# A change to a kernel

A Trainium2 kernel in Tile. Each change is traced through the code before it is run; then its result is given, and at the end why.

## The inputs

From the reference program:

~~~python
D_MODEL = 2048
BATCH = 1
SEQ = 256
DEPTH = 1
GRID_W = 64
CTX_LEN = 256
HEAD_DIM = 128
N_HEADS = D_MODEL // HEAD_DIM
N_KV_HEADS = N_HEADS // 4
WINDOW = 128
BLOCK = 128
C_CONV = D_MODEL
CONV_K = 31
FFN_HIDDEN = -(-8 * D_MODEL // (3 * 256)) * 256
ROPE_BASE = 10000.0
ALPHA = (2.0 * DEPTH) ** 0.25
BETA = (8.0 * DEPTH) ** -0.25
EPS = 1e-6
NEG_INF = -1e30
Q_COLS = N_HEADS * HEAD_DIM
KV_COLS = N_KV_HEADS * HEAD_DIM
OFF_K = Q_COLS
OFF_V = OFF_K + KV_COLS
OFF_GLU = OFF_V + KV_COLS
OFF_GATE = OFF_GLU + 2 * C_CONV
IN_COLS = OFF_GATE + 2 * D_MODEL
kernel_name = 'hybrid_gqa_conformer_dit_layer'
_first_inputs = setup_inputs
_narrow_inputs = setup_inputs
~~~

The reference program's inputs, by name, type and shape:

~~~text
x: float32 [1, 256, 2048]
c: float32 [1, 2048]
ctx: float32 [1, 256, 2048]
c_ctx: float32 [2048]
w_mod: float32 [1, 2048, 12288]
b_mod: float32 [1, 12288]
w_in: float32 [1, 2048, 11264]
attn_sink: float32 [1, 16]
conv_w: float32 [1, 31, 2048]
conv_b: float32 [1, 2048]
conv_norm_g: float32 [1, 2048]
conv_norm_b: float32 [1, 2048]
w_attn_proj: float32 [1, 2048, 2048]
w_conv_proj: float32 [1, 2048, 2048]
w_out: float32 [1, 2048, 2048]
ln1_g: float32 [1, 2048]
ln1_b: float32 [1, 2048]
w_ffn_in: float32 [1, 2048, 11264]
w_ffn_out: float32 [1, 5632, 2048]
ln2_g: float32 [1, 2048]
ln2_b: float32 [1, 2048]
~~~

## The kernel

This version passes the check below. Parts that the changes do not touch are left out, as marked.

~~~python
from contextlib import ExitStack
import numpy as np
import concourse.bass as bass
import concourse.tile as tile
from concourse import mybir
from concourse._compat import with_exitstack
F32 = mybir.dt.float32
F32R = mybir.dt.float32r
AF = mybir.ActivationFunctionType
OP = mybir.AluOpType
AX = mybir.AxisListType
ET = mybir.EngineType
PSUM = bass.MemoryType.PSUM
P = 128
SEQ = 256
D = 2048
KT = D // P
H = 16
HKV = 4
G = H // HKV
DH = 128
FF = 5632
NF = FF // P
TAPS = 31
PAD = TAPS // 2
GRID_W = 64
ALPHA = 2.0 ** 0.25
EPS = 1e-6
NEG = -1e30
SCALE = DH ** -0.5
OFF_K = H * DH
OFF_V = OFF_K + HKV * DH
OFF_A = OFF_V + HKV * DH
OFF_GT = OFF_A + D
OFF_GA = OFF_GT + D
OFF_GC = OFF_GA + D
LOADS, HEAD_LOADS = 4, 5
RAWS = 3
SPLITS, HEAD_SPLITS = 2, 3
URGENT = 2000
PIECES = {0: (3, 2, 2, 1, 0), 1: (1, 1, 2, 1, 1), 7: (3, 2, 1, 0, 0)}
BUDGET = (3.1, 2.9, 3.1, 3.1)
EXTRA = 0.9
ROWS = (60, 35, 0, 45, 50, 70, 60, 25)
ROW_GAP = 2
G1_PE_ROWS = 8
Z_GAP = 4
LATE = 5
LAST_COLS = ((0, 512), (512, 256), (768, 256))
OUT_COLS = (((0, 1024), (1024, 1024)), ((0, 512), (512, 512), (1024, 512), (1536, 256), (1792, 256)))
SLACK = 64
WS_SHIFT, AS_SHIFT, HC_SHIFT, FO_SHIFT = 32, 32, 16, 16
SCHED = {ET.PE, ET.SP, ET.DVE}
# ... lines 54 to 76 left out
def layer(ctx, tc, x, c, cx, c_ctx, w_mod, b_mod, w_in, attn_sink, conv_w, conv_b, conv_norm_g, conv_norm_b,
          w_attn_proj, w_conv_proj, w_out, ln1_g, ln1_b, w_ffn_in, w_ffn_out, ln2_g, ln2_b, consts, out):
    nc = tc.nc
    pe, act, dve, sp = nc.tensor, nc.scalar, nc.vector, nc.sync
    cp = ctx.enter_context(tc.tile_pool(name="cp", bufs=1))
    sb = ctx.enter_context(tc.tile_pool(name="sb", bufs=1))
    pp = ctx.enter_context(tc.tile_pool(name="pp", bufs=1, space=PSUM))
    ctx.enter_context(tc.manual_schedule(engines={ET.PE, ET.SP}))
    def t16(shape, name, dt=F32):
        return sb.tile(shape, dt, name=name, tag="t16", bufs=7)
    def t8(shape, name, dt=F32):
        return sb.tile(shape, dt, name=name, tag="t8", bufs=2)
    def sg(name, shape=(P, 512), dt=F32):
        return sb.tile(list(shape), dt, name=name, tag="sg", bufs=6)
    def small(n, name):
        return sb.tile([P, n], F32, name=name, tag="small" + name, bufs=2)
    def mm(name):
        return pp.tile([P, 512], F32, name=name, tag="mm", bufs=4)
    def aux(name):
        return pp.tile([P, 512], F32, name=name, tag="aux", bufs=2)
    def big(name):
        return pp.tile([P, 2, 512], F32, name=name, tag="big", bufs=1)
    def copy(o, i):
        act.activation(o, i, AF.Copy)
    def hi_lo(hi, lo, src):
        act.activation(hi, src, AF.Copy)
        dve.tensor_sub(lo, src, hi.bitcast(F32))
    cst = cp.tile([P, 1026], F32, name="cst")
    ident = cst[:, 0:128]
    ones = cst[:, 896:1024]
    sel = cst[:, 1024:1026]
    rope_c = cst[:, 128:384].rearrange("p (t d) -> p t d", t=2)
    rope_s = cst[:, 384:640].rearrange("p (t d) -> p t d", t=2)
    masks = cst[:, 640:896].rearrange("p (t d) -> p t d", t=2)
    v1 = cp.tile([P, P], F32, name="v1")
    rows = lambda a: a.rearrange("o (k f) -> (o k) f", f=P)
    cc = cp.tile([32, P], F32, name="cc")
    sp.dma_start(cc[0:16], rows(c))
    sp.dma_start(cc[16:32], rows(c_ctx))
    sp.dma_start(cst[:, 0:128], consts[:, 0:128])
    act.dma_start(cst[:, 128:1026], consts[:, 128:1026])
    nsink = cp.tile([P, H], F32, name="nsink")
    sink = cp.tile([P, H], F32, name="sink")
    act.dma_start(v1[0:32], rows(b_mod[:, 0:2 * D]))
    vT = cp.tile([P, 112], F32, name="vT")
    cwT = cp.tile([P, 496], F32, name="cwT")
    csil = cp.tile([P, KT, 32], F32, name="csil")
    ones_d = cp.tile([P, P], F32, name="ones_d")
    shv = cp.tile([P, KT, 2], F32, name="shv")
    scv = cp.tile([P, KT, 2], F32, name="scv")
    mvx = cp.tile([P, 2, 2], F32, name="mvx")
    rsx = cp.tile([P, 2], F32, name="rsx")
    mvc = cp.tile([P, 2, 2], F32, name="mvc")
    rsc = cp.tile([P, 2], F32, name="rsc")
    mod2 = cp.tile([P, 2, KT], F32, name="mod2")
    AB = cp.tile([P, 2, KT], F32, name="AB")
    conv_bT, cn_gT, cn_bT, ln1_gT, ln1_bT = (vT[:, 32 + 16 * i:48 + 16 * i] for i in range(5))
    def root(a, b, var):
        dve.tensor_scalar(a, var, EPS, None, op0=OP.add)
        act.activation(b, a, AF.Sqrt)
    def newton(r, a, b):
        dve.reciprocal(r, b)
        dve.tensor_tensor(b, r, r, OP.mult)
        dve.scalar_tensor_tensor(b, a, -0.5, b, OP.mult, OP.mult)
        dve.scalar_tensor_tensor(r, b, 1.5, r, OP.add, OP.mult)
    units = []
    now = [0, False]
    later = {}
    def defer(f, cost, half=0, d=1):
        if now[1]:
            later.setdefault((now[0] + d, half), []).append((f, cost))
        else:
            f()
    def run_later(half):
        t = 0
        for f, cost in later.pop((now[0], half), ()):
            f()
            t += cost
        return t
    class Unit:
        pass
    def unit(kind, src, work, post=None, shape=(P, 4, 512)):
        u = Unit()
        u.kind, u.src, u.work, u.post, u.shape = kind, src, work, post, list(shape)
        u.after, u.fill, u.extra, u.keep, u.direct, u.shift = [], None, 0.0, False, False, 0
        units.append(u)
        return u
    def wsrc(w, k0, c0, nk=4, ncol=512):
        return w[k0 * P:(k0 + nk) * P, c0:c0 + ncol].rearrange("(k p) n -> p k n", p=P)
    def emit_load(u, i):
        if u.kind in ("call", "f"):
            u.src()
            return
        h = u.shape[1] // 2
        u.raw = []
        for n in range(2):
            raw = sb.tile([P, h, u.shape[2]], F32, name=f"raw{i}{n}", tag="raw", bufs=2 * RAWS)
            sp.dma_start(raw, u.src[:, h * n:h * n + h])
            u.raw.append(raw)
    def emit_split(u, i, half, defer_lo=False):
        nk, nc_ = u.shape[1:]
        h = max(1, nk // 2)
        a = h * half
        if half == 0:
            u.hi, u.lo = [], []
            if u.keep:
                u.both = t16([P, 2, nk, nc_], f"hl{i}", F32R)
        if u.keep:
            hi, lo = u.both[:, 0, a:a + h], u.both[:, 1, a:a + h]
        else:
            hi, lo = (sb.tile([P, h * nc_ + SLACK], F32R, name=f"{n}{i}_{a}", tag="w" + n, bufs=2 * SPLITS)
                      [:, u.shift:u.shift + h * nc_].rearrange("p (k c) -> p k c", k=h) for n in ("hi", "lo"))
        u.hi += [hi[:, k] for k in range(h)]
        u.lo += [lo[:, k] for k in range(h)]
        src = u.raw[half]
        with tc.high_priority(offset=URGENT):
            act.activation(hi, src, AF.Copy)
            if defer_lo:
                return lambda: dve.tensor_sub(lo, src, hi.bitcast(F32))
            dve.tensor_sub(lo, src, hi.bitcast(F32))
    def spread(v):
        return v.rearrange("p (b a c) -> p a b c", a=4, c=4)
    def mm_as(ps, xh, xl, k0, u, first, last, toks=(0, 1), nk=4, cols=None):
        for ki in range(nk):
            for i, t in enumerate(toks):
                ts = slice(P * t, P * t + P)
                a, b = xh[:, k0 + ki, ts], xl[:, k0 + ki, ts]
                f, l = first and ki == 0, last and ki == nk - 1
                outs = [(ps[i], slice(0, 512))] if cols is None else \
                    [(ps[i][n], slice(512 * j, 512 * j + 512)) for n, j in enumerate(cols)]
                outs = [[spread(v) for v in (o, u.hi[ki][:, js], u.lo[ki][:, js])] for o, js in outs]
                for o, wh, wl in outs:
                    pe.matmul(o, a, wh, start=f, stop=False, skip_group_check=True)
                    pe.matmul(o, a, wl, start=False, stop=False, skip_group_check=True)
                for o, wh, wl in outs:
                    pe.matmul(o, b, wh, start=False, stop=l, skip_group_check=True)
    def mm_ws(ps, xh, xl, k0, u, first, last):
        for ct, ki in [(ct, ki) for a in (0, 2) for ct in range(4) for ki in (a, a + 1)]:
            cs = slice(P * ct, P * ct + P)
            o = ps[ct // 2][:, 256 * (ct % 2):256 * (ct % 2) + 256]
            k, l = k0 + ki, last and ki == 3
            pe.matmul(o, u.hi[ki][:, cs], xh[:, k, :], start=first and ki == 0 and ct % 2 == 0, stop=False,
                      skip_group_check=True)
            pe.matmul(o, u.hi[ki][:, cs], xl[:, k, :], start=False, stop=False, skip_group_check=True)
            pe.matmul(o, u.lo[ki][:, cs], xh[:, k, :], start=False, stop=l, skip_group_check=True)
    def chunk(lst, mul, w, c0, x2, post, name, rate=0, late=False):
        st = {}
        held = []
        for q in range(4):
            def work(u, q=q):
                if q == 0 and not u.direct:
                    st["ps"] = [mm(f"{name}{i}") for i in range(2)]
                if u.direct:
                    st["ps"] = env["direct"]
                elif not late:
                    mul(st["ps"], x2[0], x2[1], 4 * q, u, q == 0, q == 3)
                else:
                    held.append(u)
                    mul([st["ps"][0]], x2[0], x2[1], 4 * q, u, q == 0, q == 3, (0,))
                if late and q == 3:
                    post(st["ps"], 0)
                    for n, i in enumerate((2, 3, 0, 1)):
                        mul([st["ps"][1]], x2[0], x2[1], 4 * i, held[i], n == 0, n == 3, (1,))
                        if n == 1:
                            ln1_turn(0, 0)
                            ln1_turn(0, 1)
                            ln1_finish(0, 0)
                            low = split_next()
                            ln1_finish(0, 1)
                            low.pop(0)()
                            env["low"] = low
                    ffn_first(0)
                    ln1_turn(0, 2)
                    post(st["ps"], 1)
            u = unit("w", wsrc(w, 4 * q, c0), work, (lambda: post(st["ps"])) if q == 3 and not late else None)
            u.keep = late and q < 2
            u.shift = WS_SHIFT if mul is mm_ws else AS_SHIFT
            lst.append(u)
            add_rows(rate)
    class Lazy:
        def __init__(self):
            self.v = [None, None]
        def __getitem__(self, i):
            return self.v[i]
    hT, aT, yT, mT, h2T = (Lazy() for _ in range(5))
    env = {}
    def load_x(src, name):
        xt = t16([P, 2, D], name)
        for t in range(2):
            sp.dma_start(xt[:, t, :], src[P * t:P * t + P, :])
        env[name] = xt
    class Norm:
        def __init__(self, name, mv, r):
            self.name, self.mv, self.r = name, mv, r
            self.x = env[name]
            self.st = sb.tile([P, 2, 4, 6], F32, name="st" + name, tag="st", bufs=2)
            self.tm = small(4, "rs")
        def stats(self, t, qs_=range(4)):
            for q in qs_:
                dve.bn_stats(self.st[:, t, q, :], self.x[:, t, 512 * q:512 * (q + 1)])
        def root(self, t):
            a, b = self.tm[:, 2 * t:2 * t + 1], self.tm[:, 2 * t + 1:2 * t + 2]
            dve.bn_aggr(self.mv[:, t, :], self.st[:, t])
            root(a, b, self.mv[:, t, 1:2])
        def norm(self, t):
            a, b, r = self.tm[:, 2 * t:2 * t + 1], self.tm[:, 2 * t + 1:2 * t + 2], self.r[:, t:t + 1]
            newton(r, a, b)
            for h in range(2):
                hs = slice(D // 2 * h, D // 2 * h + D // 2)
                dve.tensor_scalar(self.x[:, t, hs], self.x[:, t, hs], self.mv[:, t, 0:1], r,
                                  op0=OP.subtract, op1=OP.mult)
        def turn(self, t):
            if t == 0:
                env[self.name + "T"] = t16([P, KT, SEQ], self.name + "T")
            for q in range(4):
                ps = mm(f"{self.name}t{t}{q}")
                for i in range(4):
                    k = 4 * q + i
                    pe.transpose(ps[:, P * i:P * i + P], self.x[:, t, P * k:P * k + P], ident)
                act.activation(env[self.name + "T"][:, 4 * q:4 * q + 4, P * t:P * t + P],
                               ps.rearrange("p (k s) -> p k s", k=4), AF.Copy)
    def norm_x():
        nx, nc_ = env["nx"], env["nc"] = Norm("x", mvx, rsx), Norm("ctx", mvc, rsc)
        nx.stats(0)
        nx.root(0)
        nx.norm(0)
        nx.turn(0)
        nx.stats(1)
        nx.root(1)
        nc_.stats(0, (0,))
        nx.norm(1)
        nx.turn(1)
        nc_.stats(0, (1, 2, 3))
        nc_.root(0)
        nc_.stats(1)
        nc_.norm(0)
        nc_.root(1)
        nc_.norm(1)
    def turn_ctx():
        env["nc"].turn(0)
        env["nc"].turn(1)
        vectors2()
    def vectors():
        ps = aux("cps")
        pe.transpose(ps[:, 0:32], cc, ident[0:32, 0:32])
        dve.memset(csil, 0.0)
        act.activation(csil[:, :, 0:2], ps[:, 0:32].rearrange("p (s k) -> p k s", s=2), AF.Silu)
    def vectors2():
        ps = mm("vps")
        pe.transpose(ps[:, 0:32], v1[0:32], ident[0:32, 0:32])
        dve.tensor_copy(vT[:, 0:32], ps[:, 0:32])
    def load_vectors():
        v2 = env["v2"] = sb.tile([P, 4, P], F32, name="v2", tag="sg", bufs=6)
        cw_rows = conv_w.rearrange("t (k f) -> (t k) f", f=P)
        for i, a in enumerate((conv_b, conv_norm_g, conv_norm_b, ln1_g, ln1_b)):
            act.dma_start(v1[16 * i:16 * i + 16], rows(a))
        act.dma_start(v2[:, 0:3, :], cw_rows[0:384].rearrange("(i p) f -> p i f", p=P))
        act.dma_start(v2[0:112, 3, :], cw_rows[384:496])
        act.dma_start(sink, bass.AP(tensor=attn_sink.tensor, offset=attn_sink.offset, ap=[[0, P], [1, H]]))
    def vectors3():
        ps = aux("vps3")
        pe.transpose(ps[:, 0:80], v1[0:80], ident[0:80, 0:80])
        dve.tensor_copy(vT[:, 32:112], ps[:, 0:80])
    def vectors4():
        v2 = env["v2"]
        ps = aux("vps2")
        for i in range(4):
            n = 128 if i < 3 else 112
            pe.transpose(ps[:, P * i:P * i + n], v2[0:n, i, :], ident[0:n, 0:n])
        dve.tensor_copy(cwT, ps[:, 0:496])
        dve.tensor_scalar(nsink, sink, -1.0, None, op0=OP.mult)
        dve.tensor_scalar(ones_d, ones, 1.0 / D, None, op0=OP.mult)
    def mod_head(k0, kind):
        st = {}
        c0 = (0, D)[kind] + P * k0
        def load(q):
            if f"wm{kind}" not in env:
                env[f"wm{kind}"] = t16([P, KT, 2 * P], f"wm{kind}")
            st["w"] = env[f"wm{kind}"]
            sp.dma_start(st["w"][:, 8 * q:8 * q + 8, :], wsrc(w_mod, 8 * q, c0, 8, 2 * P))
        def evac():
            st["a"] = sg(f"moda{k0}{kind}", (P, 2 * P))
            act.activation(st["a"], st["ps"][:, 0:2 * P], AF.Copy)
        def reduce():
            ps = aux(f"modr{k0}{kind}")
            for i in range(2):
                pe.matmul(ps[:, 2 * i:2 * i + 2], st["a"][:, P * i:P * i + P], sel, start=i == 0, stop=i == 1,
                          skip_group_check=True)
            ks = slice(k0, k0 + 2)
            bm = vT[:, 16 * kind + k0:16 * kind + k0 + 2].unsqueeze(2).to_broadcast([P, 2, 2])
            r = ps[:, 0:4].rearrange("p (k s) -> p k s", s=2)
            if kind == 0:
                dve.tensor_tensor(shv[:, ks, :], r, bm, OP.add)
            else:
                dve.scalar_tensor_tensor(scv[:, ks, :], r, 1.0, bm, OP.add, OP.add)
        us = []
        for q in range(2):
            def work(u, q=q):
                if q == 0:
                    st["ps"] = aux(f"mod{k0}{kind}")
                for i in range(8):
                    j = i % 4
                    pe.matmul(st["ps"][32 * j:32 * j + 32, 0:2 * P], csil[:, 8 * q + i, :], st["w"][:, 8 * q + i, :],
                              start=q == 0 and i < 4, stop=q == 1 and i >= 4, skip_group_check=True,
                              tile_position=(0, 32 * j))
            us.append(unit("f", lambda q=q: load(q), work, evac if q == 1 else None))
        return us, reduce
    def modulate(k0, srcs=(1, 0)):
        if hT[0] is None:
            hT.v = [t16([P, KT, SEQ], "hhi", F32R), t16([P, KT, SEQ], "hlo", F32R)]
        ks = slice(k0, k0 + 2)
        for s in srcs:
            src = ("x", "ctx")[s]
            if s == 0:
                hi, lo = hT[0][:, ks, :], hT[1][:, ks, :]
            else:
                if k0 == 0:
                    hc = t8([P, 2048 + SLACK // 4], "hc", F32R)
                    env["hc"] = hc[:, HC_SHIFT:HC_SHIFT + 2048].rearrange("p (a b c s) -> p a b c s", a=2, b=2, c=2)
                hi, lo = (env["hc"][:, k0 // 2 % 2, i] for i in range(2))
            xT = env[src + "T"]
            tmp = sg(f"hm{s}{k0}", (P, 2, SEQ))
            for i in range(2):
                k = k0 + i
                dve.tensor_scalar(tmp[:, i, :], xT[:, k, :], scv[:, k, s:s + 1], shv[:, k, s:s + 1],
                                  op0=OP.mult, op1=OP.add)
            hi_lo(hi, lo, tmp)
    def rope(dst, ps, t):
        v = ps.rearrange("p (h d) -> p h d", h=G)
        dv = dst.rearrange("p (h d) -> p h d", h=G)
        cb = rope_c[:, t, :].unsqueeze(1).to_broadcast([P, G, DH])
        dve.tensor_tensor(dv, v, cb, OP.mult)
        t2 = sg("rope")
        pv = ps.rearrange("p (h a f e) -> p h a f e", h=G, a=2, f=2)
        tv = t2.rearrange("p (h a f e) -> p h a f e", h=G, a=2, f=2)
        sv = rope_s[:, t, :].rearrange("p (a f e) -> p a f e", a=2, f=2)
        for f in range(2):
            sbk = sv[:, :, f, :].unsqueeze(1).to_broadcast([P, G, 2, 32])
            dve.tensor_tensor(tv[:, :, :, f, :], pv[:, :, :, 1 - f, :], sbk, OP.mult)
        dve.tensor_add(dst, dst, t2)
    pieces = []
    def run_pieces(n):
        for _ in range(min(n, len(pieces))):
            pieces.pop(0)()
    def kv_piece(u, k0, i, kind, s):
        k = k0 + i
        if s == 0:
            if k == 0:
                env[f"kv{kind}"] = [mm(f"kv{kind}{t}") for t in range(2)]
            ps, f, l = env[f"kv{kind}"], k == 0, k == KT - 1
            hi, lo = hT[0][:, k, :], hT[1][:, k, :]
        else:
            if i == 0:
                b = env["kvb"] = big(f"kvc{k0}{kind}")
            b = env["kvb"]
            ps, f, l = [b[:, 0, :], b[:, 1, :]], i == 0, i == 1
            hi, lo = (env["hc"][:, k0 // 2 % 2, z, i, :] for z in range(2))
        cs = slice(512 * kind, 512 * kind + 512)
        for t in range(2):
            ts = slice(P * t, P * t + P)
            o, wh, wl = (spread(v) for v in (ps[t], u.hi[i][:, cs], u.lo[i][:, cs]))
            pe.matmul(o, hi[:, ts], wh, start=f, stop=False, skip_group_check=True)
            pe.matmul(o, hi[:, ts], wl, start=False, stop=False, skip_group_check=True)
            pe.matmul(o, lo[:, ts], wh, start=False, stop=l, skip_group_check=True)
        if s == 1 and i == 1:
            if "kx" not in env:
                env["kx"] = t8([P, 2, 2, 512], "kx")
                kv = t16([P, 4096], "kvt")
                env["kT"] = kv[:, 0:2048].rearrange("p (h k) -> p h k", h=HKV)
                env["v"] = kv[:, 2048:4096].rearrange("p (k f) -> p k f", k=4)
            dst = env["kx"][:, 1] if kind == 0 else env["v"][:, 2:4, :]
            if k0 > 0:
                dve.tensor_add(dst, b, dst)
            elif kind == 0:
                copy(dst, b)
            else:
                dve.tensor_copy(dst, b)
    def kv_unit(k0):
        order = ((0, 1), (0, 0), (1, 1), (1, 0))
        def work(u):
            for kind, s in order:
                for i in range(2):
                    pieces.append(lambda kind=kind, s=s, i=i: kv_piece(u, k0, i, kind, s))
        unit("w", wsrc(w_in, k0, OFF_K, 2, 1024), work, shape=(P, 2, 1024)).shift = AS_SHIFT
    def kv_rope():
        kr = env["kr"] = env["kx"][:, 0]
        env["kc"] = env["kx"][:, 1]
        for t in range(2):
            act.activation(env["v"][:, t, :], env["kv1"][t], AF.Copy)
        for t in range(2):
            rope(kr[:, t, :], env["kv0"][t], t)
    def kv_finish():
        for s, src in enumerate((env["kr"], env["kc"])):
            for t in range(2):
                ps = aux(f"kt{s}{t}").rearrange("p (h k) -> p h k", h=HKV)
                for h in range(HKV):
                    pe.transpose(ps[:, h, :], src[:, t, DH * h:DH * h + DH], ident)
                copy(env["kT"][:, :, 256 * s + P * t:256 * s + P * t + P], ps)
    def q_post(j, ps):
        if j == 0:
            s1, s2 = t16([P, 4096], "scr1"), t8([P, 2048], "scr2")
            env["p"] = s1[:, 0:2048].rearrange("p (h k) -> p h k", h=G)
            env["pT"] = s1[:, 2048:4096].rearrange("p (k q) -> p k q", k=4)
            env["qT"] = s2[:, 0:1024].rearrange("p (h s) -> p h s", h=G)
            env["qr"] = s2[:, 1024:2048].rearrange("p (t f) -> p t f", t=2)
            env["at"] = t16([P, H, SEQ], "at")
        for t in range(2):
            defer(lambda t=t: rope(env["qr"][:, t, :], ps[t], t), 2.4, 1)
    def q_transpose():
        for h2 in range(2):
            ps = aux("qt").rearrange("p (h s) -> p h s", h=2)
            for i in range(2):
                for t in range(2):
                    h = 2 * h2 + i
                    pe.transpose(ps[:, i, P * t:P * t + P], env["qr"][:, t, DH * h:DH * h + DH], ident)
            copy(env["qT"][:, 2 * h2:2 * h2 + 2, :], ps)
    def scores(j, b, h2):
        ps = big(f"s{j}{b}{h2}")
        p = env["p"]
        for i in range(2):
            pe.matmul(ps[:, i, :], env["qT"][:, 2 * h2 + i, P * b:P * b + P], env["kT"][:, j, :], start=True, stop=True)
        sm = small(10, "sm")
        ks = slice(P * (1 - b), P * (1 - b) + P)
        h0 = G * j + 2 * h2
        def first():
            dve.tensor_tensor(ps[:, :, ks], ps[:, :, ks], masks[:, b, :].unsqueeze(1).to_broadcast([P, 2, P]), OP.add)
            dve.tensor_reduce(sm[:, 0:2], ps, axis=AX.X, op=OP.max)
            dve.scalar_tensor_tensor(sm[:, 2:4], sm[:, 0:2], -SCALE, nsink[:, h0:h0 + 2], OP.mult, OP.min)
            dve.tensor_add(sm[:, 4:6], sink[:, h0:h0 + 2], sm[:, 2:4])
            for i in range(2):
                act.activation(p[:, 2 * h2 + i, :], ps[:, i, :], AF.Exp, bias=sm[:, 2 + i:3 + i], scale=SCALE,
                               accum_out=sm[:, 6 + i:7 + i])
            act.activation(sm[:, 4:6], sm[:, 4:6], AF.Exp)
        def second():
            dve.tensor_add(sm[:, 6:8], sm[:, 6:8], sm[:, 4:6])
            dve.reciprocal(sm[:, 8:10], sm[:, 6:8])
            for i in range(2):
                act.activation(p[:, 2 * h2 + i, :], p[:, 2 * h2 + i, :], AF.Copy, scale=sm[:, 8 + i:9 + i])
        defer(first, 1.9)
        defer(second, 0.2, 0, 2)
    def p_transpose(h2):
        for h in (2 * h2, 2 * h2 + 1):
            ps = aux(f"pt{h}").rearrange("p (k q) -> p k q", k=4)
            for kt in range(4):
                pe.transpose(ps[:, kt, :], env["p"][:, h, P * kt:P * kt + P], ident)
            copy(env["pT"][:, :, P * h:P * h + P], ps)
    def p_values(j, b):
        ps = mm("pv")
        for kt in range(4):
            pe.matmul(ps, env["v"][:, kt, DH * j:DH * j + DH], env["pT"][:, kt, :], start=kt == 0, stop=kt == 3)
        pv = ps.rearrange("p (h q) -> p h q", h=G)
        hs, qs = slice(G * j, G * j + G), slice(P * b, P * b + P)
        copy(env["at"][:, hs, qs], pv)
    def split_attn():
        aT.v = [t16([P, H, SEQ], "ahi", F32R), t16([P, H, SEQ], "alo", F32R)]
        for q in range(4):
            ks = slice(4 * q, 4 * q + 4)
            defer(lambda ks=ks: hi_lo(aT[0][:, ks, :], aT[1][:, ks, :], env["at"][:, ks, :]), 1.15, q % 2, 1 + q // 2)
# ... lines 535 to 537 left out
        def place(k):
            k -= KT - n
            return k // (n // 4), 4 - n // 4 + k % (n // 4)
        def start():
            acc = t8([P, D], name)
            env[name] = acc
            nc.gpsimd.memset(acc, 0.0)
            act.dma_start(acc[0:1, :], b_mod[:, c0:c0 + D])
        rows_start[name] = start
        def work(u, k):
            acc = env[name]
            for n in range(2):
                a = acc[:, D // 2 * n:D // 2 * n + D // 2]
                dve.scalar_tensor_tensor(a, u.raw[n].rearrange("p a b -> p (a b)"), csil[:, k, 0:1], a, OP.mult,
                                         OP.add)
        def work_pe(u, k):
            j, q = place(k)
            ps = aux(f"{name}p{k}")
            for i in range(4):
                pe.matmul(ps[32 * i:32 * i + 32, :], csil[:, 4 * q + i, :], u.raw[i // 2][:, i % 2, :], start=True,
                          stop=True, skip_group_check=True, tile_position=(0, 32 * i))
            a = env[name][:, 512 * j:512 * j + 512]
            defer(lambda: dve.tensor_add(a, ps, a), 0.6)
        def make(k):
            if k >= KT - n:
                j, q = place(k)
                return unit("p", wsrc(w_mod, 4 * q, c0 + 512 * j), lambda u: work_pe(u, k))
            return unit("m", w_mod[k * P:(k + 1) * P, c0:c0 + D].rearrange("p (a b) -> p a b", a=4),
                        lambda u: work(u, k))
        return make
    def mod_bcast(name):
        acc = env[name]
        def piece(j):
            ps = aux(name + f"b{j}")
            js = slice(512 * j, 512 * j + 512)
            pe.matmul(ps, ones, acc[:, js], start=True, stop=True)
            act.activation(acc[:, js], ps, AF.Copy)
        return [lambda j=j: piece(j) for j in range(4)]
    def mod_cols(name, dst):
        acc = env[name]
        def piece(j):
            ps = aux(name + f"c{j}").rearrange("p (k s) -> p k s", k=4)
            for i in range(4):
                k = 4 * j + i
                pe.transpose(ps[:, i, :], acc[:, P * k:P * k + P], ident)
            defer(lambda: dve.tensor_reduce(dst[:, 4 * j:4 * j + 4], ps, axis=AX.X, op=OP.add), 0.6)
        return [lambda j=j: piece(j) for j in range(4)]
    end_of_slot = []
    env["glu_done"] = 0
    def gt_post(j, ps):
        env[f"sg{j}"] = []
        for i in range(2):
            s = sg(f"gt{j}{i}")
            act.activation(s, ps[i], AF.Sigmoid)
            env[f"sg{j}"].append(s)
# ... lines 593 to 601 left out
        def mul():
            for i in range(2):
                dve.tensor_tensor(u[:, 2 * i:2 * i + 2, PAD:PAD + SEQ], ps[i].rearrange("p (k s) -> p k s", k=2),
                                  env[f"sg{j}"][i].rearrange("p (k s) -> p k s", k=2), OP.mult)
            env["glu_done"] = j + 1
        defer(mul, 1.2)
    def conv(j):
        y, u, k0 = env["y"], env["u"][j % 3], 4 * j
        for tap in range(TAPS):
            for ct in range(4):
                k = k0 + ct
                src = u[:, ct, tap:tap + SEQ]
                w = cwT[:, KT * tap + k:KT * tap + k + 1]
                if tap == 0:
                    dve.tensor_scalar(y[:, k, :], src, w, conv_bT[:, k:k + 1], op0=OP.mult, op1=OP.add)
                else:
                    dve.scalar_tensor_tensor(y[:, k, :], src, w, y[:, k, :], OP.mult, OP.add)
                yield 0.4
    def col_sum(src, t):
        for i in range(2):
            ks = slice(4 * i, 4 * i + 4)
            dve.tensor_add(t[:, ks, :], src[:, ks, :], src[:, 8 + 4 * i:12 + 4 * i, :])
            yield 1.14
        for n in (4, 2, 1):
            dve.tensor_add(t[:, 0:n, :], t[:, 0:n, :], t[:, n:2 * n, :])
            yield 0.06 + 0.27 * n
    def col_mean(t, name):
        ps = aux(name)[:, 0:SEQ]
        pe.matmul(ps, ones_d, t[:, 0, :], start=True, stop=True)
        env[name] = ps
# ... lines 632 to 667 left out
        def scale(q):
            ks = slice(4 * q, 4 * q + 4)
            dve.tensor_tensor(y[:, ks, :], y[:, ks, :], r.unsqueeze(1).to_broadcast([P, 4, SEQ]), OP.mult)
            for k in range(4 * q, 4 * q + 4):
                act.activation(y[:, k, :], y[:, k, :], AF.Silu, bias=cn_bT[:, k:k + 1], scale=cn_gT[:, k:k + 1])
# ... lines 673 to 683 left out
    def run_background(budget):
        credit[0] = min(credit[0] + budget, budget + 1)
        while credit[0] > 0:
            cost = next(bg, None)
            if cost is None:
                credit[0] = 0.0
                return
            credit[0] -= cost
    def finish_background():
        for _ in bg:
            for f in end_of_slot:
                f()
            end_of_slot.clear()
    def ap_post(j, ps):
        if j == 0:
            env["m1"] = t16([P, KT, SEQ], "m1")
        for i in range(2):
            def mul(i=i, ks=slice(4 * j + 2 * i, 4 * j + 2 * i + 2)):
                dve.tensor_tensor(env["m1"][:, ks, :].rearrange("p k s -> p (k s)"), ps[i], env[f"sga{j}"][i], OP.mult)
            defer(mul, 0.6)
    def gc_post(j, ps):
        if j == 0:
            env["gc"] = t16([P, KT, SEQ], "gc")
        for i in range(2):
            ks = slice(4 * j + 2 * i, 4 * j + 2 * i + 2)
            act.activation(env["gc"][:, ks, :].rearrange("p k s -> p (k s)"), ps[i], AF.Sigmoid)
# ... lines 710 to 713 left out
            def merge(i=i, ks=slice(4 * j + 2 * i, 4 * j + 2 * i + 2)):
                g = env["gc"][:, ks, :].rearrange("p k s -> p (k s)")
                m = env["m1"][:, ks, :].rearrange("p k s -> p (k s)")
                dve.tensor_tensor(g, ps[i], g, OP.mult)
                dve.tensor_add(m, m, g)
            def parts(ks=slice(4 * j + 2 * i, 4 * j + 2 * i + 2)):
                hi_lo(mT[0][:, ks, :], mT[1][:, ks, :], env["m1"][:, ks, :])
            defer(merge, 1.2, 0)
            defer(parts, 0.6, 1)
    def renorm_x():
        z = env["z"]
        for t in range(2):
            defer(lambda t=t: dve.tensor_scalar(z[:, t, :], z[:, t, :], mvx[:, t, 0:1], rsx[:, t:t + 1],
                                                op0=OP.subtract, op1=OP.mult), 1.2, t, Z_GAP)
    def residual(z, c0, nc_, ps, g, t, st=None, alpha=ALPHA):
        js = slice(c0, c0 + nc_)
        tmp = sg(f"res{t}", (P, nc_))
        dve.tensor_tensor(tmp, ps, g[:, js], OP.mult)
        if alpha is None:
            dve.tensor_add(z[:, t, js], z[:, t, js], tmp)
        else:
            dve.scalar_tensor_tensor(z[:, t, js], z[:, t, js], alpha, tmp, OP.mult, OP.add)
        if st is not None:
            w = D // st.shape[2]
            for q in range(c0 // w, (c0 + nc_) // w):
                dve.bn_stats(st[:, t, q, :], z[:, t, w * q:w * q + w])
    def wo_post(j, ps, t=None):
        if j == 0:
            env["st1"] = sb.tile([P, 2, 4, 6], F32, name="st1", tag="st", bufs=2)
        if t is None:
            for i in range(2):
                defer(lambda i=i: residual(env["z"], 512 * j, 512, ps[i], env["g1"], i, env["st1"]), 1.8, i)
        else:
            residual(env["z"], 512 * j, 512, ps[t], env["g1"], t, env["st1"])
            ln1(t)
# ... lines 749 to 753 left out
        def norm(q):
            hs = slice(512 * q, 512 * q + 512)
            dve.tensor_scalar(z[:, t, hs], z[:, t, hs], mv[:, 0:1], r, op0=OP.subtract, op1=OP.mult)
# ... lines 757 to 779 left out
        def rest(q):
            ln1_turn(1, q)
            ln1_finish(1, q)
        for q in (2, 3):
            ffn[q - 2].after.append(lambda q=q: rest(q))
    def ln1_turn(t, q):
        z = env["z"]
        if (t, q) == (1, 2):
            env["n1"] = big("n1")
        ps = env["n1"][:, q - 2, :] if t == 1 and q >= 2 else (aux, aux, mm, mm)[q](f"n{t}{q}")
        ps = env[f"n{t}{q}"] = ps.rearrange("p (k s) -> p k s", k=4)
        for i in range(4):
            k = 4 * q + i
            pe.transpose(ps[:, i, :], z[:, t, P * k:P * k + P], ident)
    def ffn_first(t):
        if t == 0:
            env["direct"] = [mm(f"fg0{i}") for i in range(2)]
        for ki in range(4):
            for ct in range(4):
                o = env["direct"][ct // 2][:, 256 * (ct % 2) + P * t:256 * (ct % 2) + P * t + P]
                pe.matmul(o, ffn[0].raw[ki // 2][:, ki % 2, P * ct:P * ct + P], env[f"h2q0{t}"][:, ki, :],
                          start=t == 0 and ki == 0 and ct % 2 == 0, stop=False, skip_group_check=True)
    def ln1_finish(t, q, parts=1):
        assert env["ab"]
        ps, ts = env[f"n{t}{q}"], slice(P * t, P * t + P)
# ... lines 805 to 815 left out
    def ab():
        dve.scalar_tensor_tensor(AB[:, 0, :], mod2[:, 1, :], 1.0, ln1_gT, OP.add, OP.mult)
        dve.scalar_tensor_tensor(AB[:, 1, :], mod2[:, 1, :], 1.0, ln1_bT, OP.add, OP.mult)
        dve.tensor_add(AB[:, 1, :], AB[:, 1, :], mod2[:, 0, :])
        env["ab"] = True
    def bcast_rows(a, b, name):
        t = t16([P, 2, D], name)
        for i, s in enumerate((a, b)):
            act.dma_start(t[:, i, :], bass.AP(tensor=s.tensor, offset=s.offset, ap=[[0, P], [1, D]]))
        env[name] = t
    def x_new(t):
        z, l = env["z"], env["ln1"]
        dve.tensor_tensor(z[:, t, :], z[:, t, :], l[:, 0, :], OP.mult)
        dve.tensor_tensor(z[:, t, :], z[:, t, :], l[:, 1, :], OP.add)
    def fg_post(j, ps):
        if j == 0:
            env["hid"] = [t16([P, KT, SEQ], f"hid{i}") for i in range(3)]
        env[f"sgf{j}"] = []
        for i in range(2):
            s = sg(f"fg{j}{i}")
            act.activation(s, ps[i], AF.Silu)
            env[f"sgf{j}"].append(s)
    def fu_post(j, ps):
        for i in range(2):
            k = 4 * j + 2 * i
            o = env["hid"][k // KT][:, k % KT:k % KT + 2, :].rearrange("p k s -> p (k s)")
            dve.tensor_tensor(o, ps[i], env[f"sgf{j}"][i], OP.mult)
# ... lines 843 to 846 left out
        def work(u):
            if first:
                if hf == 0:
                    env["fo0"] = [[mm(f"fo0{t}{j}") for j in range(2)] for t in range(2)]
                else:
                    b = big("fo1")
                    env["fo1"] = [[b[:, 0, :], b[:, 1, :]], [aux("fo10"), aux("fo11")]]
            fo = env[f"fo{hf}"]
            if late:
                i = q - (nq - LATE)
                if i == 0:
                    env["held"] = []
                    env["hr"] = [t8([P, 2, 4, SEQ], "hr0", F32R)]
                if i == 2:
                    env["hr"].append(t16([P, 2, 2 * LATE - 4, SEQ], "hr1", F32R))
                b, n = (env["hr"][0], 2 * i) if i < 2 else (env["hr"][1], 2 * i - 4)
                hr = [b[:, s, n:n + 2, :] for s in range(2)]
            else:
                hr = [sg(f"hr{hf}{q}{i}", (P, 2, SEQ), F32R) for i in range(2)]
            hi_lo(hr[0], hr[1], env["hid"][k // KT][:, k % KT:k % KT + 2, :])
            if not late:
                if hf == 1 and q == nq - LATE - 1:
                    mm_as(fo[:1], hr[0], hr[1], 0, u, False, False, (0,), nk=2, cols=(0, 1))
                    mm_as([[fo[1][0]]], hr[0], hr[1], 0, u, False, False, (1,), nk=2, cols=(0,))
                    mm_as([[fo[1][1]]], hr[0], hr[1], 0, u, False, True, (1,), nk=2, cols=(1,))
                    return
                mm_as(fo, hr[0], hr[1], 0, u, first, last, nk=2, cols=(0, 1))
                return
            env["held"].append((u, hr))
            if i == 1:
                residual(env["z"], 1536, 512, fo[1][1], env["g2"], 1)
            mm_as(fo[:1], hr[0], hr[1], 0, u, first, last, (0,), nk=2, cols=(0, 1))
            if last:
                for j in range(2):
                    fo_res(1, 0, j)
                ln2(0)
                for c0, n in LAST_COLS:
                    cs = slice(c0, c0 + n)
                    o = fo[1][0] if c0 == 0 else mm(f"fol{c0}")[:, 0:n]
                    for v, h in env["held"]:
                        for ki in range(2):
                            ts = slice(P, 2 * P)
                            f, l = c0 > 0 and v is env["held"][0][0] and ki == 0, v is u and ki == 1
                            pe.matmul(o, h[0][:, ki, ts], v.hi[ki][:, cs], start=f, stop=False,
                                      skip_group_check=True)
                            pe.matmul(o, h[0][:, ki, ts], v.lo[ki][:, cs], start=False, stop=False,
                                      skip_group_check=True)
                            pe.matmul(o, h[1][:, ki, ts], v.hi[ki][:, cs], start=False, stop=l,
                                      skip_group_check=True)
                    residual(env["z"], 1024 + c0, n, o, env["g2"], 1, env["st2"], ALPHA if c0 == 0 else None)
                ln2(1)
# ... lines 898 to 901 left out
    def fo_res(hf, t, j):
        if "st2" not in env:
            env["st2"] = sb.tile([P, 2, 8, 6], F32, name="st2", tag="st2", bufs=1)
        residual(env["z"], 1024 * hf + 512 * j, 512, env[f"fo{hf}"][t][j], env["g2"], t, env["st2"])
# ... lines 906 to 909 left out
        def first(q):
            hs = slice(512 * q, 512 * q + 512)
            dve.scalar_tensor_tensor(z[:, t, hs], z[:, t, hs], mv[:, 0:1], l[:, 0, hs], OP.subtract, OP.mult)
# ... lines 913 to 926 left out
    rows_make = {n: mod_row(n, D * i) for n, i in (("g1", 2), ("sh2", 3), ("sc2", 4), ("g2", 5))}
    rows_left = [(n, k) for n in ("g1", "sh2", "sc2", "g2") for k in range(KT)]
    rows_done = {"g1": lambda: mod_bcast("g1"), "sh2": lambda: mod_cols("sh2", mod2[:, 0, :]),
                 "sc2": lambda: mod_cols("sc2", mod2[:, 1, :]) + [lambda: defer(ab, 0.3)],
# ... lines 931 to 933 left out
    def plan_start(name):
        plan.extend([rows_start[name], None])
        due[1] = len(plan)
    plan_start("g1")
    def add_rows(rate):
        due[0] += rate
        due[1] -= 1
        if plan:
            f = plan.pop(0)
            if f:
                units[-1].after.append(f)
        if due[0] >= 100 and due[1] < 0 and rows_left and (rows_left[0][0] != "g2" or "ffn" in env):
            due[0] -= 100
            n, k = rows_left.pop(0)
            rows_make[n](k)
            if k == KT - 1:
                if n == "g1":
                    plan_start("sh2")
                plan.extend([None] * ROW_GAP + [lambda f=f, n=n: later_done(n, f) for f in range(5)])
                if n in ("sh2", "sc2"):
                    plan_start("sc2" if n == "sh2" else "g2")
    pieces_of = {}
    def later_done(n, i):
        if n not in pieces_of:
            pieces_of[n] = rows_done[n]()
        if i < len(pieces_of[n]):
            pieces_of[n][i]()
    def call(f):
        return unit("call", lambda: None, lambda u: f())
    call(vectors)
    unit("call", lambda: load_x(x, "x"), lambda u: None)
    unit("call", lambda: load_x(cx, "ctx"), lambda u: None)
    call(norm_x)
    for gi in range(KT // 2):
        us, red0 = mod_head(2 * gi, 0)
        if gi == 0:
            call(turn_ctx)
        us1, red1 = mod_head(2 * gi, 1)
        us = us + us1
        for i, u in enumerate(us):
            u.after.append(lambda i=i, n=PIECES.get(gi, PIECES[0]): run_pieces(n[i]))
        us1[0].after.append(red0)
        def end(gi=gi, red1=red1):
            run_pieces(PIECES.get(gi, PIECES[0])[4])
            red1()
            if gi > 0:
                modulate(2 * gi)
                return
            emit_split(units[KV0], KV0, 0)
            modulate(0, (1,))
            emit_split(units[KV0], KV0, 1)
            modulate(0, (0,))
            state["split"] = KV0 + 1
        if gi == 2:
            us[0].after.append(load_vectors)
        if gi == 4:
            us[1].after.append(vectors3)
        if gi == 5:
            us[1].after.append(vectors4)
        call(end)
        kv_unit(2 * gi)
        if gi == 0:
            KV0 = len(units) - 1
    HEAD = len(units)
    call(lambda: run_pieces(100))
    call(kv_rope)
    call(lambda: dve.memset(csil[:, :, 1:2], 0.0))
    glu, qs, pairs, gcu, cpu, wou, ffn, fo = ([] for _ in range(8))
    def glu_chunk(j, rate):
        chunk(glu, mm_ws, w_in, OFF_GT + 512 * j, hT, lambda ps: gt_post(j, ps), f"gt{j}", rate)
        chunk(glu, mm_ws, w_in, OFF_A + 512 * j, hT, lambda ps: a_post(j, ps), f"a{j}", rate)
    for j in range(3):
        glu_chunk(j, ROWS[min(j, 1)])
    for j in range(4):
        chunk(qs, mm_as, w_in, 512 * j, hT, lambda ps, j=j: q_post(j, ps), f"q{j}", ROWS[2])
    glu_chunk(3, ROWS[2])
    def ga(j):
        chunk(pairs, mm_ws, w_in, OFF_GA + 512 * j, hT, lambda ps: gt_post(f"a{j}", ps), f"ga{j}", ROWS[3])
    def ap(j):
        chunk(pairs, mm_ws, w_attn_proj, 512 * j, aT, lambda ps: ap_post(j, ps), f"ap{j}", ROWS[3])
# ... lines 1014 to 1017 left out
    for j in range(4):
        if j == 3:
            unit("call", lambda: load_x(x, "z"), lambda u: renorm_x())
        chunk(cpu, mm_ws, w_conv_proj, 512 * j, yT, lambda ps, j=j: cp_post(j, ps), f"cp{j}", ROWS[5])
    for j in range(4):
        chunk(wou, mm_as, w_out, 512 * j, mT, lambda ps, t=None, j=j: wo_post(j, ps, t), f"wo{j}", ROWS[6],
              late=j == 3)
    assert rows_left[0] == ("g2", 0)
    env["ffn"], due[0] = True, 0
    for j in range(11):
        chunk(ffn, mm_ws, w_ffn_in, 512 * j, h2T, lambda ps, j=j: fg_post(j, ps), f"fg{j}", ROWS[7] if j else 0)
        chunk(ffn, mm_ws, w_ffn_in, FF + 512 * j, h2T, lambda ps, j=j: fu_post(j, ps), f"fu{j}", ROWS[7] if j else 0)
    for hf in range(2):
        for q in range(NF // 2):
            fo.append(ffn_out_unit(hf, q))
    glu[0].after.append(kv_finish)
    seq = qs + glu[24:] + pairs
    todo = [[] for _ in range(32)]
# ... lines 1036 to 1043 left out
    for u, t in zip(seq, todo):
        for n, f, a in sorted(t, key=lambda x: x[0]):
            u.after.append(lambda f=f, a=a: f(*a))
            u.extra += (3.5, 1.7, 1.8, 1.8)[n]
    seq[24].after.append(split_attn)
    for us, n in ((glu[8:24], 0), (qs + glu[24:], 1), (pairs, 2), (gcu, 3)):
        for u in us:
            u.fill = n
    pairs[-1].after.append(lambda: env.update(ap_done=True))
    gcu[-1].after.append(lambda: finish_background())
    ffn[0].direct = True
    ffn[8].after.append(lambda: bcast_rows(ln1_g, ln1_b, "ln1"))
    ffn[16].after.append(lambda: x_new(0))
    ffn[18].after.append(lambda: x_new(1))
    fo[1].after.append(lambda: bcast_rows(ln2_g, ln2_b, "ln2"))
    for i in range(4):
        fo[NF // 2 + 1 + 2 * i].after.append(lambda i=i: fo_res(0, i // 2, i % 2))
    state = {"split": 0}
    def split_next():
        n = state["split"]
        while units[n].direct:
            n += 1
        state["split"] = n + 1
        return [emit_split(units[n], n, h, True) for h in range(2)]
    loaded = ahead = 0
    mid = ExitStack()
    mid.enter_context(tc.manual_schedule(engines=SCHED | {ET.Activation}))
# ... lines 1071 to 1094 left out
        def more():
            if u is wou[-1] or split >= (min(loaded, HEAD) if i < HEAD - 1 else loaded):
                return False
            if now[1]:
                return u.kind not in "mp" and sum(v.kind == "w" for v in units[i:split]) < SPLITS
            return split < i + (SPLITS if i >= HEAD else 0 if split <= KV0 else HEAD_SPLITS)
# ... lines 1101 to 1127 left out
_INS = ['x', 'c', 'ctx', 'c_ctx', 'w_mod', 'b_mod', 'w_in', 'attn_sink', 'conv_w', 'conv_b', 'conv_norm_g',
        'conv_norm_b', 'w_attn_proj', 'w_conv_proj', 'w_out', 'ln1_g', 'ln1_b', 'w_ffn_in', 'w_ffn_out', 'ln2_g',
        'ln2_b']
_OUT = (SEQ, D)
def kernel(**inputs):
# ... lines 1133 to 1136 left out
    for name in _INS:
# ... lines 1138 to 1140 left out
        args.append(nc.dram_tensor(f"in_{name}_dram", a.shape, F32, kind="ExternalInput").ap())
    arrays["consts_dram"] = constants()
    args.append(nc.dram_tensor("consts_dram", arrays["consts_dram"].shape, F32, kind="ExternalInput").ap())
    args.append(nc.dram_tensor("out_0_dram", _OUT, F32, kind="ExternalOutput").ap())
# ... lines 1145 to 1149 left out
~~~

## The check

Each version is built for the chip and then run in the instruction-level simulator with its race detector on. The run must end, and the outputs must be finite and agree with the reference within bounds. A version can fail by a data race, a semaphore race, a deadlock, NaN or inf, wrong values, a read of memory that it has not written, or a refusal by the build. The simulator fills memory that was never written with NaN and refuses most reads of bytes that still belong to an earlier tile. Tile gives a tile its slot at its first write; tiles of one tag take their slots in the order in which the code first writes them, while other ready work may be reordered; a deadlock over slots is found when the kernel is built.

## Change 1, to the kernel above

~~~diff
--- before.py
+++ after.py
@@ -38,7 +38,7 @@
 RAWS = 3
 SPLITS, HEAD_SPLITS = 2, 3
 URGENT = 2000
-PIECES = {0: (3, 2, 2, 1, 0), 1: (1, 1, 2, 1, 1), 7: (3, 2, 1, 0, 0)}
+PIECES = {0: (3, 2, 2, 1, 0), 1: (0, 0, 1, 1, 0), 7: (3, 2, 1, 0, 0)}
 BUDGET = (3.1, 2.9, 3.1, 3.1)
 EXTRA = 0.9
 ROWS = (60, 35, 0, 45, 50, 70, 60, 25)
@@ -114,7 +114,7 @@
     sp.dma_start(cc[0:16], rows(c))
     sp.dma_start(cc[16:32], rows(c_ctx))
     sp.dma_start(cst[:, 0:128], consts[:, 0:128])
-    act.dma_start(cst[:, 128:1026], consts[:, 128:1026])
+    act.dma_start(cst[:, 896:1026], consts[:, 896:1026])
     nsink = cp.tile([P, H], F32, name="nsink")
     sink = cp.tile([P, H], F32, name="sink")
     act.dma_start(v1[0:32], rows(b_mod[:, 0:2 * D]))
@@ -261,7 +261,7 @@
     hT, aT, yT, mT, h2T = (Lazy() for _ in range(5))
     env = {}
     def load_x(src, name):
-        xt = t16([P, 2, D], name)
+        xt = env[name] if name in env else t16([P, 2, D], name)
         for t in range(2):
             sp.dma_start(xt[:, t, :], src[P * t:P * t + P, :])
         env[name] = xt
@@ -285,37 +285,43 @@
                 hs = slice(D // 2 * h, D // 2 * h + D // 2)
                 dve.tensor_scalar(self.x[:, t, hs], self.x[:, t, hs], self.mv[:, t, 0:1], r,
                                   op0=OP.subtract, op1=OP.mult)
-        def turn(self, t):
-            if t == 0:
+        def turn(self, t, after=lambda: None):
+            if self.name + "T" not in env:
                 env[self.name + "T"] = t16([P, KT, SEQ], self.name + "T")
             for q in range(4):
-                ps = mm(f"{self.name}t{t}{q}")
+                if self.name == "x":
+                    ps = mm(f"xt{t}{q}")
+                elif q < 2:
+                    b = b if q else big(f"ctxt{t}")
+                    ps = b[:, q, :]
+                else:
+                    ps = aux(f"ctxt{t}{q}")
                 for i in range(4):
                     k = 4 * q + i
                     pe.transpose(ps[:, P * i:P * i + P], self.x[:, t, P * k:P * k + P], ident)
                 act.activation(env[self.name + "T"][:, 4 * q:4 * q + 4, P * t:P * t + P],
                                ps.rearrange("p (k s) -> p k s", k=4), AF.Copy)
+                if q == 0:
+                    after()
     def norm_x():
-        nx, nc_ = env["nx"], env["nc"] = Norm("x", mvx, rsx), Norm("ctx", mvc, rsc)
+        nx = Norm("x", mvx, rsx)
         nx.stats(0)
         nx.root(0)
         nx.norm(0)
         nx.turn(0)
         nx.stats(1)
         nx.root(1)
-        nc_.stats(0, (0,))
         nx.norm(1)
         nx.turn(1)
-        nc_.stats(0, (1, 2, 3))
+        vectors2()
+    def norm_ctx():
+        nc_ = env["nc"] = Norm("ctx", mvc, rsc)
+        nc_.stats(0)
         nc_.root(0)
         nc_.stats(1)
         nc_.norm(0)
         nc_.root(1)
         nc_.norm(1)
-    def turn_ctx():
-        env["nc"].turn(0)
-        env["nc"].turn(1)
-        vectors2()
     def vectors():
         ps = aux("cps")
         pe.transpose(ps[:, 0:32], cc, ident[0:32, 0:32])
@@ -327,6 +333,7 @@
         dve.tensor_copy(vT[:, 0:32], ps[:, 0:32])
     def load_vectors():
         v2 = env["v2"] = sb.tile([P, 4, P], F32, name="v2", tag="sg", bufs=6)
+        act.dma_start(cst[:, 128:896], consts[:, 128:896])
         cw_rows = conv_w.rearrange("t (k f) -> (t k) f", f=P)
         for i, a in enumerate((conv_b, conv_norm_g, conv_norm_b, ln1_g, ln1_b)):
             act.dma_start(v1[16 * i:16 * i + 16], rows(a))
@@ -351,6 +358,8 @@
         c0 = (0, D)[kind] + P * k0
         def load(q):
             if f"wm{kind}" not in env:
+                if kind == 1:
+                    env["ctxT"] = t16([P, KT, SEQ], "ctxT")
                 env[f"wm{kind}"] = t16([P, KT, 2 * P], f"wm{kind}")
             st["w"] = env[f"wm{kind}"]
             sp.dma_start(st["w"][:, 8 * q:8 * q + 8, :], wsrc(w_mod, 8 * q, c0, 8, 2 * P))
@@ -381,7 +390,7 @@
                               tile_position=(0, 32 * j))
             us.append(unit("f", lambda q=q: load(q), work, evac if q == 1 else None))
         return us, reduce
-    def modulate(k0, srcs=(1, 0)):
+    def modulate(k0, srcs=(1, 0), mid=lambda: None):
         if hT[0] is None:
             hT.v = [t16([P, KT, SEQ], "hhi", F32R), t16([P, KT, SEQ], "hlo", F32R)]
         ks = slice(k0, k0 + 2)
@@ -400,6 +409,7 @@
                 k = k0 + i
                 dve.tensor_scalar(tmp[:, i, :], xT[:, k, :], scv[:, k, s:s + 1], shv[:, k, s:s + 1],
                                   op0=OP.mult, op1=OP.add)
+            mid()
             hi_lo(hi, lo, tmp)
     def rope(dst, ps, t):
         v = ps.rearrange("p (h d) -> p h d", h=G)
@@ -452,7 +462,7 @@
             else:
                 dve.tensor_copy(dst, b)
     def kv_unit(k0):
-        order = ((0, 1), (0, 0), (1, 1), (1, 0))
+        order = ((0, 1), (0, 0), (1, 1), (1, 0)) if k0 else ((0, 0), (1, 0), (0, 1), (1, 1))
         def work(u):
             for kind, s in order:
                 for i in range(2):
@@ -961,13 +971,13 @@
     def call(f):
         return unit("call", lambda: None, lambda u: f())
     call(vectors)
-    unit("call", lambda: load_x(x, "x"), lambda u: None)
-    unit("call", lambda: load_x(cx, "ctx"), lambda u: None)
+    def load_first():
+        load_x(x, "x")
+        env["ctx"] = t16([P, 2, D], "ctx")
+    unit("call", load_first, lambda u: None)
     call(norm_x)
     for gi in range(KT // 2):
         us, red0 = mod_head(2 * gi, 0)
-        if gi == 0:
-            call(turn_ctx)
         us1, red1 = mod_head(2 * gi, 1)
         us = us + us1
         for i, u in enumerate(us):
@@ -979,11 +989,12 @@
             if gi > 0:
                 modulate(2 * gi)
                 return
-            emit_split(units[KV0], KV0, 0)
-            modulate(0, (1,))
+            modulate(0, (0,), emit_split(units[KV0], KV0, 0, True))
             emit_split(units[KV0], KV0, 1)
-            modulate(0, (0,))
             state["split"] = KV0 + 1
+        if gi == 1:
+            us[0].after.append(lambda: env["nc"].turn(0))
+            us[1].after.append(lambda: env["nc"].turn(1, lambda: modulate(0, (1,))))
         if gi == 2:
             us[0].after.append(load_vectors)
         if gi == 4:
@@ -994,6 +1005,8 @@
         kv_unit(2 * gi)
         if gi == 0:
             KV0 = len(units) - 1
+            units[KV0].after.append(lambda: run_pieces(4))
+            unit("call", lambda: load_x(cx, "ctx"), lambda u: norm_ctx())
     HEAD = len(units)
     call(lambda: run_pieces(100))
     call(kv_rope)
~~~

### Trace

1. The diff, hunk by hunk.
- `PIECES[1]` becomes (0, 0, 1, 1, 0).
- The `act.dma_start` load of `cst` shrinks to columns 896:1026; columns 128:896 move into `load_vectors`.
- `load_x` reuses `env[name]` when it exists.
- `Norm.turn` creates the T tile only if absent; ctx transposes go to `big` (q 0, 1) and `aux` (q 2, 3); `after()` runs after q 0.
- `norm_x` handles x only and calls `vectors2`; `norm_ctx` is new; `turn_ctx` is removed.
- `mod_head.load` creates `ctxT` (tag t16) just before `wm1`.
- `modulate` gains `mid()` before `hi_lo`.
- `kv_unit(0)` orders the s=0 pieces first.
- `load_first` loads x and creates `ctx` without writing it.
- `end` at gi 0 defers the lo split of half 0 and modulates only x.
- At gi 1 the ctx turns and `modulate(0, (1,))` are added; after KV0 come `run_pieces(4)` and the ctx load with `norm_ctx`.

2. Constants. `ident` (0:128), `ones` (896:1024) and `sel` (1024:1026) still load at the start. `rope_c`, `rope_s` and `masks` lie in 128:896 and load at gi 2. Their first readers are `kv_rope` after `HEAD` and `scores`, both later. `vT[:, 0:32]` is written by `vectors2` in `norm_x`, ahead of `red0` at gi 0. Closed.

3. `load_x`. `z` is not in `env` when it is loaded, so it gets a fresh tile. `ctx` is filled by the unit after KV0, and `norm_ctx` is the work of that same unit, so the read follows the load.

4. Piece queue; the question is whether a ctx piece runs before `hc` holds its half. Each unit runs its work and then `after`; `run_pieces` was appended ahead of the turns.
- KV0 work queues 8 pieces; `run_pieces(4)` takes (0,0)×2 and (1,0)×2, which read `hT[:, 0:2]`, written by `modulate(0, (0,))`. 4 remain.
- gi 1: `us[0]` runs 0 pieces, then `turn(0)`. `us[1]` runs 0 pieces, then `turn(1)` with `modulate(0, (1,))`, which writes `hc[:, 0]`. That call reads `ctxT[:, 0:2, :]`, written at q 0 of both turns.
- `us[2]` runs (0,1) i=0, `us[3]` runs (0,1) i=1; `end` runs 0 and then `modulate(2)`, which writes `hc[:, 1]`. 2 remain, plus 8 from KV1, making 10.
- gi 2 runs 3+2+2+1 = 8: the 2 of KV0, then 6 of KV1. `modulate(4)` then overwrites `hc[:, 0]`, whose KV0 readers are done.
- Each later group leaves the last two pieces, (1,0), which read only `hT`. The passing version has the same backlog: 8 queued, 6 run in gi 1. `run_pieces(100)` empties the last 4+8.
No piece reads a stale or unwritten `hc`.

5. PSUM tags. `kv0` and `kv1` take all 4 `mm` slots at k=0, after the `xt` tiles and `vps` are read out, and hold them until `kv_rope`. The ctx turns therefore must avoid `mm`, and they do. In each turn `b` is bound at q 0 and reused at q 1. `big` (bufs 1) goes to `ctxt0`, `ctxt1`, then `kvb` at `us[2]`, each released by ACT copies traced before the next write. `aux` (bufs 2): during `turn(0)`, `mod20` holds one slot until `evac` at `us[1]`; `ctxt02` and `ctxt03` take the other slot in turn. The ACT copy of q 2 precedes the PE transposes of q 3, so no cycle forms there.

6. Split. `emit_split(..., True)` returns the lambda that `mid()` calls once, since `srcs` has one entry. It writes `lo` before `kv_piece` reads it. The `whi`/`wlo` tags have 4 slots, two units. KV0 now holds its two until gi 2, piece 2, while KV1 holds the other two. The split look-ahead sits in the main loop, which is left out. The passing schedule also kept KV0 pieces queued into gi 1's end, so this is a smaller risk and stays open.

7. Tag t16 has 7 slots. The tiles of the head are x, ctx, xT, ctxT, wm0, wm1, hhi, hlo and kvt, nine in all.
Passing order of first writes: x, ctx, then wm0 and wm1, then xT, ctxT (`turn_ctx` at gi 0). That is 6. At the end of gi 0, hhi and hlo come; x was released after `nx.turn(1)` and ctx after `turn_ctx`. Live: xT, ctxT, wm0, wm1, hhi, hlo, then kvt as the seventh.

8. New order. The `tile()` calls for `ctx` and `ctxT` were placed early, but a slot is given at the first write.
- x: DMA in `load_first`. wm0 and wm1: loads of gi 0. xT: `nx.turn(0)`.
- x is released after `nx.turn(1)`.
- ctx: DMA at the unit after KV0, possibly issued a few units ahead. hhi and hlo: end of gi 0.
- Live at that point: xT, wm0, wm1, hhi, hlo, ctx, which is 6.
- `turn(0)` writes ctxT: 7 live.
- `turn(1)` makes the last read of ctx, so ctx is released: 6 live.
- `us[3]` runs (0,1) i=1, which creates `kvt`. Its first write is at kind 1, `dve.tensor_copy(dst, b)` into `env["v"]`, in gi 2: 7 live.
The peak is 7 and every write finds a slot whose holder has finished earlier in trace order. If slots rotated by `tile()` call, the order x, ctx, wm0, xT or ctxT, wm1, hhi would give hlo the slot of x and kvt the slot of ctx, which also closes. Later tiles start from the same seven live tiles as before.

9. Tags sg and t8. `hc` is first written in gi 1 and `kx` after it, two tiles for two slots. In `turn(1)`, `tmp` is written by DVE and consumed at once by `hi_lo`. The ACT half of `hi_lo` falls between the copies of q 0 and q 1; it needs only the q 0 copy and `scv`/`shv[:, 0:2]` from gi 0.

10. Queue order. The ctx DMA on SP needs a t16 slot; at most x, xT, wm0, wm1, hhi and hlo precede it, so one is free. The `wm0` reload for gi 1 waits on PE reads of gi 0 only. The `kv0` accumulation still opens at k=0 with `start=f` and proceeds in k order, and `dst` for k0=0 is copied before k0=2 adds to it.

11. Weighing. No step reached a failure. The riskiest new access is the read of `env["hc"]` by the KV0 ctx pieces, closed by `PIECES[1]` starting (0, 0) and `turn(1, lambda: modulate(0, (1,)))` running first. The t16 count peaks at exactly 7 of 7. A slot deadlock through the unprinted look-ahead is the remaining possibility. The forecast is a pass.

Verdict before the run: it passes the check (chance of passing: 77 in 100).

### Result

The version passed the check. It also gave the right result on a Trainium2 chip.

## Why change 1 passed

A near version deadlocked:

~~~text
DeadlockException: Deadlock detected!
Tile ctxt00_325 (needed by I-326, InstMatmult from kernel.py::295) is waiting for a slot of tag 'mm' of pool 'pp' (bufs=4); all of that tag's slots are held by kv00_256, kv01_257, kv10_270, kv11_271.
If the tiles on a line above must be live at the same time, raise bufs= for their tag or give some of them another tag.
  line 1152, in kernel: with tile.TileContext(nc) as tc:
~~~

From that version to this one:

~~~diff
--- before.py
+++ after.py
@@ -290,5 +290,11 @@
                 env[self.name + "T"] = t16([P, KT, SEQ], self.name + "T")
             for q in range(4):
-                ps = mm(f"{self.name}t{t}{q}")
+                if self.name == "x":
+                    ps = mm(f"xt{t}{q}")
+                elif q < 2:
+                    b = b if q else big(f"ctxt{t}")
+                    ps = b[:, q, :]
+                else:
+                    ps = aux(f"ctxt{t}{q}")
                 for i in range(4):
                     k = 4 * q + i
~~~

The tightest place is the moved ctx transposes. `kv_unit(0)` now orders the s=0 pieces first, and `units[KV0].after.append(lambda: run_pieces(4))` runs them at once. At k == 0, `[mm(f"kv{kind}{t}") for t in range(2)]` takes two tiles per kind: 2 × 2 = 4, all of `bufs=4`. These accumulate up to k = 15 and are read only in `kv_rope`. `env["nc"].turn(0)` now comes at gi 1, inside that lifetime.

The rule follows from the code and the message: a tag with four slots cannot serve a fifth tile while the four holders are released only by work that depends on the fifth tile's first write or stands behind it in a fixed order, as here in the order that `manual_schedule` fixes on PE. The branch in `turn` respects it: only x uses `mm`; ctx uses `big` for q 0 and 1, `aux` for q 2 and 3, each freed by its ACT copy.

The near version kept `ps = mm(f"{self.name}t{t}{q}")`. Its message shows ctxt00_325 waiting on tag 'mm', held by kv00_256, kv01_257, kv10_270, kv11_271. These four are read only in `kv_rope`, which the code traces after that transpose. The original kernel has the same `mm` line, protected there because `call(turn_ctx)` ran at gi 0, before any kv piece.

The trace in hindsight. Step 5 decided it, naming the four `mm` holders; step 4 closed the `hc` reads. One sentence of step 4 is false for gi 7: `PIECES[7]` runs 3 + 2 + 1 = 6 of 10 pieces and leaves four, not two, and the two (1,1) pieces among them read `hc[:, 0]`; that is safe, because `modulate(14)` writes `hc[:, 1]`.

Step 8's aside on rotation by `tile()` call is loosely worded: "xT or ctxT" must be read as both, which gives seven calls (x, ctx, wm0, ctxT, wm1, xT, hhi) and puts hlo eighth and kvt ninth, as the step concludes. The aside decides nothing, because Tile gives a slot at the first write. The main count, peak 7 of 7, stands.

Steps 6, 8 and 10 rested on the left-out main loop for load and split look-ahead. The pass settles step 6's open doubt on `whi`/`wlo` and step 11's remaining deadlock.

To carry over. When a change moves PSUM-writing work later, past the start of long accumulations, count the live tiles of its tag at the new position against `bufs`. If accumulators hold every slot and are released only by work that depends on the moved work or stands behind it in an engine's fixed order, the moved work cannot use that tag.
